# A change to a kernel

A Trainium2 kernel in raw Bass. Each change is traced through the code before it is run; then its result is given, and at the end why.

## The inputs

From the reference program:

~~~python
D_MODEL = 1024
BATCH = 1
SEQ = 512
DEPTH = 1
GRID_W = 64
CTX_LEN = 256
N_BRANCH = 4
BR_W = D_MODEL // 2
RWKV_HS = 64
RWKV_H = BR_W // RWKV_HS
RWKV_W_LORA = 64
RWKV_A_LORA = 64
RWKV_G_LORA = 128
RWKV_GN_EPS = 64e-5
L2_EPS = 1e-12
CONV_K = 31
LRU_BLOCKS = 8
LRU_BS = BR_W // LRU_BLOCKS
LRU_CONV = 4
LRU_C = 8.0
RET_H = 4
RET_DK = 64
RET_DV = BR_W // RET_H
RET_CHUNK = 128
ROPE_BASE = 10000.0
N_EXPERTS = 32
N_GROUPS = 4
EXPERTS_PER_GROUP = N_EXPERTS // N_GROUPS
TOP_K = 2
D_EXPERT = D_MODEL // 2
MOE_BLOCK = 128
RMS_EPS = 1e-6
LN_EPS = 1e-5
F32 = jnp.float32
RWKV_COLS = (('r', BR_W), ('k', BR_W), ('v', BR_W), ('wlo0', RWKV_W_LORA), ('wlo1', RWKV_W_LORA),
             ('alo0', RWKV_A_LORA), ('alo1', RWKV_A_LORA), ('glo', RWKV_G_LORA))
RWKV_WIDTH = 3 * BR_W + 2 * RWKV_W_LORA + 2 * RWKV_A_LORA + RWKV_G_LORA
IN_WIDTH = RWKV_WIDTH + 4 * BR_W + 2 * RET_H * RET_DK + 2 * BR_W + N_BRANCH * D_MODEL
kernel_name = 'hybrid_flow_backbone_block'
~~~

The reference program's inputs, by name, type and shape:

~~~text
x: float32 [1, 512, 1024]
c: float32 [1, 1024]
ctx: float32 [1, 256, 1024]
c_ctx: float32 [1024]
w_ada: float32 [1, 1024, 6144]
b_ada: float32 [1, 6144]
norm1_g: float32 [1, 1024]
norm2_g: float32 [1, 1024]
w_in: float32 [1, 1024, 9600]
b_merge: float32 [1, 4096]
rwkv_mu_prev: float32 [1, 1920]
rwkv_mu_next: float32 [1, 1920]
rwkv_w0: float32 [1, 2, 512]
rwkv_w2: float32 [1, 2, 64, 512]
rwkv_a0: float32 [1, 2, 512]
rwkv_a2: float32 [1, 2, 64, 512]
rwkv_g2: float32 [1, 128, 512]
rwkv_k_k: float32 [1, 512]
rwkv_k_a: float32 [1, 512]
rwkv_r_k: float32 [1, 512]
rwkv_gn_g: float32 [1, 512]
rwkv_gn_b: float32 [1, 512]
rwkv_proj: float32 [1, 512, 1024]
conv_w: float32 [1, 31, 512]
conv_b: float32 [1, 512]
conv_ln_g: float32 [1, 512]
conv_ln_b: float32 [1, 512]
conv_proj: float32 [1, 512, 1024]
lru_conv_w: float32 [1, 2, 4, 512]
lru_conv_b: float32 [1, 2, 512]
lru_wr: float32 [1, 2, 8, 64, 64]
lru_br: float32 [1, 2, 512]
lru_wi: float32 [1, 2, 8, 64, 64]
lru_bi: float32 [1, 2, 512]
lru_lambda: float32 [1, 2, 512]
lru_proj: float32 [1, 512, 1024]
ret_gn_g: float32 [1, 512]
ret_gn_b: float32 [1, 512]
ret_proj: float32 [1, 512, 1024]
w_out: float32 [1, 1024, 1024]
w_router: float32 [1024, 32]
b_router: float32 [32]
e_w1: float32 [1, 32, 1024, 512]
e_w3: float32 [1, 32, 1024, 512]
e_w2: float32 [1, 32, 512, 1024]
final_g: float32 [1024]
~~~

## The kernel

This version passes the check below. Parts that the changes do not touch are left out, as marked.

~~~python
from contextlib import ExitStack
import numpy as np
import concourse.bass as bass
from concourse import mybir
F32 = mybir.dt.float32
I32 = mybir.dt.int32
U32 = mybir.dt.uint32
BF16 = mybir.dt.bfloat16
ALU = mybir.AluOpType
ACT = mybir.ActivationFunctionType
AX = mybir.AxisListType.X
P = 128
D = 1024
KT = D // P
CTX, LAT = 256, 512
# ... lines 16 to 23 left out
HT = HALF // P
# ... lines 25 to 30 left out
CONV_K = 31
LOGW = -float(np.exp(-0.5))
GW = 256
RSLOT = 4
SLOTW = KT * GW
C_R, C_K, C_V, C_LORA = 0, 512, 1024, 1536
C_CVAL, C_CGATE, C_LX, C_LG = 1920, 2432, 2944, 3456
# ... lines 38 to 40 left out
        self.eng, self.sem, self.base, self.k = eng, sem, 0, 0
# ... lines 42 to 52 left out
class Arena:
    def __init__(self, sb, at, end):
        self.sb, self.at, self.end = sb, at, end
    def take(self, *shape):
        n = int(np.prod(shape))
        a = self.sb[:, self.at:self.at + n]
        self.at += n
        assert self.at <= self.end, (self.at, self.end)
        if len(shape) == 2:
            a = a.rearrange("p (a b) -> p a b", a=shape[0])
        if len(shape) == 3:
            a = a.rearrange("p (a b c) -> p a b c", a=shape[0], b=shape[1])
        return a
def shape_constants():
# ... lines 67 to 83 left out
    at, off = {}, 0
    for n in names:
        at[n] = (off, c[n].shape[1])
# ... lines 87 to 120 left out
def place_rows():
    at, n = {}, 0
    for name, k in ROWS:
        if n % P + k > P:
            n = (n // P + 1) * P
        at[name] = n
        n += k
# ... lines 128 to 140 stand in the diff
    for m in range(KT):
        for h in range(2):
            g.append(("merge%d" % (2 * m + h),
                      [("w_in", C_MERGE + (2 * h + b) * D + m * P, P, b * P) for b in range(2)], 2))
# ... lines 145 to 150 stand in the diff
_n = 0
for _g in GROUPS:
    TILE0[_g[0]] = _n
# ... lines 154 to 157 left out
CLEARED = {"rows": 0, "zeros": 1, "lora": 2, "raw": 4, "lx": 6, "u": 7, "wb": 8}
TURNED = {"rows": 0, "x": 1, "v": 1 + KT, "z": 7 + KT, "h2": 7 + KT + BT}
class Kernel:
    def __init__(self, nc, ctx, ins, out):
        self.nc, self.ctx, self.ins, self.out = nc, ctx, ins, out
        words = 53100
        self.sb = ctx.enter_context(nc.sbuf_tensor("arena", [P, words], F32))
        self.bank = [ctx.enter_context(nc.psum_tensor("bank%d" % b, [P, 512], F32))[:, :] for b in range(8)]
# ... lines 166 to 171 left out
        self.silu_c = a.take(KT, 2)
# ... lines 173 to 183 left out
        self.mod_dram = dram("mod_rows", (1, 6 * D), F32)
# ... lines 185 to 187 left out
    def sem(self, name):
        if name not in self.sems:
            self.sems[name] = self.ctx.enter_context(self.nc.semaphore(name))
        return self.sems[name]
# ... lines 192 to 194 left out
    def col(self, name, j, n=1):
        r = ROWAT[name] + j
        return self.cols[:, r // P, r % P:r % P + n]
    def region(self, at=None):
        return Arena(self.sb, self.free if at is None else at, self.words)
    def slot(self, name, w=GW):
        return self.ring[:, GIDX[name] % RSLOT, :].rearrange("p (k n) -> p k n", k=KT)[:, :, 0:w]
    def await_weights(self, eng, name):
        n = GIDX[name]
        total = sum(16 * len(GROUPS[g][1]) for g in range(n % RSLOT, n + 1, RSLOT))
        eng.wait_ge(self.sem("weights%d" % (n % RSLOT)), total)
def bc(ap, shape):
    return ap.to_broadcast(shape)
def weights_sync(k, sp, first, last):
    for n in range(first, last):
        name, loads, _ = GROUPS[n]
        if n >= RSLOT:
            old = GROUPS[n - RSLOT]
            sp.wait_ge(k.sem("tile_done"), TILE0[old[0]] + old[2])
        for src, col, w, at in loads:
            view = k.ins[src][0].rearrange("(k p) n -> p k n", p=P)[:, :, col:col + w]
            dst = k.ring[:, n % RSLOT, :].rearrange("p (k n) -> p k n", k=KT)[:, :, at:at + w]
            sp.dma_start(dst, view).then_inc(k.sem("weights%d" % (n % RSLOT)), 16)
class Stage1:
    def __init__(self, k):
# ... lines 220 to 227 stand in the diff
        self.rs = k.small[:, 8:8 + NCH]
    def sync(self, sp):
        k = self.k
        sp.wait_ge(k.sem("cleared"), 1)
        sp.dma_start(k.const, k.ins["const_tables"]).then_inc(k.sem("const_in"), 16)
        n = 0
        for name, cnt in ROWS:
# ... lines 235 to 237 left out
                src = src.rearrange("%s -> (%s)" % (" ".join(names), " ".join(names)))
# ... lines 239 to 253 stand in the diff
        sp.dma_start(k.list_dram.rearrange("(p b) a -> p (b a)", p=P),
                     k.zeros[:, 0:NPAIR].bitcast(I32)).then_inc(k.sem("rows_zeroed"), 16)
        weights_sync(k, sp, GIDX["v1"], WLAST)
    def tensor(self, pe):
        k = self.k
        pe.wait_ge(k.sem("const_in"), 16)
        pe.wait_ge(k.sem("rows_in"), 16 * (len(ROWS) + 1))
        pe.wait_ge(k.sem("cleared"), 1)
        for t in range(NROWT):
# ... lines 263 to 269 stand in the diff
            ins = pe.matmul(k.bank[7][:, 2 * j:2 * j + 2], self.mod[0:2, j * P:(j + 1) * P], k.c("ident")[0:2, 0:2],
# ... lines 271 to 273 left out
        for d in range(KT):
            if d >= 2:
                pe.wait_ge(k.sem("h_ready"), 2 * (d - 1))
# ... lines 277 to 280 left out
                pe.transpose(ctx[:, t * P:(t + 1) * P], self.X[:, t, d * P:(d + 1) * P], k.c("ident"))
# ... lines 282 to 289 stand in the diff
        if n >= 2:
            pe.wait_ge(k.sem("tile_free"), n - 1)
        w = k.slot("ada%d" % n)
        bank = k.bank[2 * (n % 2)]
        for kt in range(KT):
            pe.matmul(bank[0:2, 0:GW], k.silu_c[:, kt, :], w[:, kt, :], start=(kt == 0), stop=False)
        pe.matmul(bank[0:2, 0:GW], k.c("ones")[0:1, 0:2], self.bada[0:1, n * GW:(n + 1) * GW],
                  start=False, stop=True).then_inc(k.sem("tile_done"), 1)
    def scalar(self, act):
        k = self.k
        act.wait_ge(k.sem("cols_ready"), 1)
        act.activation(k.silu_c[:, :, 0], k.col("c", 0, 8), ACT.Silu).then_inc(k.sem("silu_ready"), 1)
        act.activation(k.silu_c[:, :, 1], k.col("c_ctx", 0, 8), ACT.Silu).then_inc(k.sem("silu_ready"), 1)
        act.wait_ge(k.sem("x_in"), 32)
        for t in range(NCH):
            if t:
                act.wait_ge(k.sem("squared"), t)
# ... lines 307 to 313 stand in the diff
        k = self.k
# ... lines 315 to 318 left out
        dve.tensor_scalar(self.ss, self.ss, 1.0 / D, 1e-6, ALU.mult, ALU.add).then_inc(k.sem("variance"), 1)
# ... lines 320 to 329 left out
        for d in range(KT):
            dve.wait_ge(k.sem("turned"), TURNED["x"] + d + 1)
            dve.tensor_scalar(k.hT[:, d, 0:CTX], k.bank[6 + d % 2][:, 0:CTX], k.modA[:, d, 1:2], k.modc[:, d, 1:2],
                              ALU.mult, ALU.add).then_inc(k.sem("h_ready"), 1)
            dve.tensor_scalar(k.hT[:, d, CTX:TOK], k.bank[4 + d % 2], k.modA[:, d, 0:1], k.modc[:, d, 0:1],
                              ALU.mult, ALU.add).then_inc(k.sem("h_ready"), 1)
    def gpsimd(self, pool):
        k = self.k
        pool.memset(self.rows, 0.0).then_inc(k.sem("cleared"), 1)
        pool.memset(k.zeros, 0.0).then_inc(k.sem("cleared"), 1)
def project(k, pe, name, j, ctx, w=P):
    T = TILE0[name] + j
    if j == 0:
        k.await_weights(pe, name)
    pe.wait_ge(k.sem("tile_free"), T - 1)
    wt = k.slot(name)
    lat, cb = k.bank[2 * (T % 2)], k.bank[2 * (T % 2) + 1]
    for kt in range(KT):
        lhs = wt[:, kt, j * P:(j + 1) * P]
        if ctx:
            pe.matmul(cb[:, 0:CTX], lhs, k.hT[:, kt, 0:CTX], start=(kt == 0), stop=(kt == KT - 1))
        last = pe.matmul(lat[:, 0:LAT], lhs, k.hT[:, kt, CTX:TOK], start=(kt == 0), stop=(kt == KT - 1))
    last.then_inc(k.sem("tile_done"), 1)
# ... lines 353 to 359 stand in the diff
    return slice(at, at + n) if isinstance(at, int) else bass.ds(at, n)
class Stage2:
    def __init__(self, k):
        self.k = k
        a = k.region()
        self.R = a.take(HT, LAT)
        self.KK = a.take(HT, TOK)
        self.B = [a.take(HT, TOK) for d in range(2)]
        self.KD = [a.take(HT, TOK) for d in range(2)]
# ... lines 369 to 374 stand in the diff
        self.kac = a.take(4)
        self.Y = k.Ar.rearrange("p a b -> p (a b)").rearrange("p (a b) -> p a b", a=LCH)
        at = a.at
        self.st = []
        for d in range(2):
            s = {}
            if d == 0:
                at = a.at
# ... lines 383 to 396 left out
        self.lw, self.at = b.take(2, TOK), b.take(2, TOK)
# ... lines 398 to 412 left out
    def await_state(self, eng, d, g, i):
# ... lines 414 to 420 stand in the diff
        pool.wait_ge(k.sem("cleared"), CLEARED["lora"] + 2)
        for g in range(2):
# ... lines 423 to 432 left out
            ins.then_inc(k.sem("cleared"), 1)
# ... lines 434 to 442 left out
        pool.dma_start(self.gng, k.ins["rwkv_gn_g"].to_broadcast([P, BW])).then_inc(k.sem("gn_in"), 16)
        pool.dma_start(self.gnb, k.ins["rwkv_gn_b"].to_broadcast([P, BW])).then_inc(k.sem("gn_in"), 16)
    def chunk(self, d, i, lat):
        return i if d == 0 else i * -1 + (NCH + CCH - 1 if lat else CCH - 1)
    def tensor(self, pe):
        k = self.k
        for g in range(2):
            if g:
                self.loops_done(pe, g)
            else:
                pe.wait_ge(k.sem("h_ready"), 2 * KT)
                project(k, pe, "lora0", 0, True)
                project(k, pe, "lora0", 1, True)
                project(k, pe, "lora1", 0, False)
            for j in range(HT):
                project(k, pe, "r%d" % g, j, False)
# ... lines 459 to 471 stand in the diff
                                       self.VT[:, j, t * P:(t + 1) * P], k.c("ident"))
# ... lines 473 to 478 stand in the diff
                    ins = pe.matmul(k.bank[3][:, o:o + 2], self.SQ[:, j, CTX + c * P:CTX + (c + 1) * P], k.c("head2"),
# ... lines 480 to 483 left out
            for q in range(8):
# ... lines 485 to 489 left out
                w, src = (self.a2, self.alo) if isa else (self.w2, self.wlo)
# ... lines 491 to 497 stand in the diff
        pe.wait_ge(k.sem("lora_ready"), 2)
# ... lines 499 to 501 left out
        for j in range(BT):
            pe.wait_ge(k.sem("z_ready"), LCH)
# ... lines 504 to 509 stand in the diff
        k = self.k
# ... lines 511 to 577 left out
        for d in range(2):
            s = self.st[d]
            pe.wait_ge(k.sem("u_copied"), 2 * it + d + 1)
            if lat:
                for h in range(GH):
                    o, hv = banks[d][1][:, h * HS:(h + 1) * HS], slice(h * HS, (h + 1) * HS)
                    pe.matmul(o, s["ARall"][:, h, 1, :], s["S0"][:, h // 2, :], start=True, stop=False)
                    pe.matmul(o, s["LR"][:, h, 1, :], s["U"][:, hv], start=False, stop=False)
                    ins = pe.matmul(o, s["MK"][:, h, 1, :], s["Vc"][:, hv], start=False, stop=True)
                ins.then_inc(k.sem("y_done"), 1)
            for j in range(HT):
                for x, (a, v) in enumerate(((0, s["U"]), (1, s["Vc"]))):
                    for par in range(2):
                        hv = slice((2 * j + par) * HS, (2 * j + par + 1) * HS)
                        ins = pe.matmul(banks[d][0][HS * par:HS * par + HS, j * HS:(j + 1) * HS], s["tok"][:, a, hv], v[:, hv],
                                        start=(x == 0), stop=(x == 1))
# ... lines 594 to 600 stand in the diff
            act.wait_ge(k.sem("cleared"), CLEARED["raw"] + g + 1)
            tiles = ([("lora0", 0, 1), ("lora0", 1, 1), ("lora1", 0, 0)] if g == 0 else [])
# ... lines 603 to 609 stand in the diff
                raw = self.raw[:, n % 2, :]
# ... lines 611 to 616 stand in the diff
                act.activation(self.glo, self.glo, ACT.Sigmoid).then_inc(k.sem("lora_ready"), 1)
            for j in range(HT):
                act.wait_ge(k.sem("variance"), NORM["kk"] + HT * g + j + 1)
                act.activation(self.cs[:, j, :], self.cs[:, j, :], ACT.Sqrt).then_inc(k.sem("root"), 1)
            for t in range(3):
                act.wait_ge(k.sem("turned"), TURNED["v"] + 3 * g + t + 1)
                act.activation(self.V[:, 2 * t:2 * t + 2, g * HALF:(g + 1) * HALF],
                               k.bank[t].rearrange("p (a b) -> p a b", a=2), ACT.Copy).then_inc(k.sem("v_copied"), 1)
            for q in range(8):
# ... lines 626 to 628 left out
                    act.wait_ge(k.sem("unit_used"), 4 * g + q // 2 - 1)
                dst = (self.at if isa else self.lw)[:, q // 2 % 2, :]
# ... lines 631 to 636 stand in the diff
            self.chunk_loops(act, lambda i, lat, nxt, nlat: self.chunk_scalar(act, g, i, lat, nxt, nlat))
        act.wait_ge(k.sem("variance"), NORM["gn"] + 1)
        rstd = self.rstd.rearrange("p a b -> p (a b)")
        act.activation(rstd, rstd, ACT.Sqrt).then_inc(k.sem("root"), 1)
        for j in range(BT):
            act.wait_ge(k.sem("turned"), TURNED["z"] + j + 1)
            act.activation(k.Ar[:, j, :], k.bank[4 + j], ACT.Copy).then_inc(k.sem("rwkv_out"), 1)
# ... lines 644 to 648 left out
    def chunk_scalar(self, act, g, i, lat, nxt, nlat):
        k = self.k
        it = NCH * g + i
        for d in range(2):
            s = self.st[d]
            act.wait_ge(k.sem("tok_done"), 2 * it + d + 1)
            act.activation(s["tok"].rearrange("p a b -> p (a b)"), k.bank[4 * d], ACT.Copy).then_inc(k.sem("tok_copied"), 1)
        for d in range(2):
            s = self.st[d]
            act.wait_ge(k.sem("rhs_done"), 2 * it + d + 1)
            act.activation(s["rhs"], k.bank[4 * d][:, 0:HALF], ACT.Copy).then_inc(k.sem("rhs_copied"), 1)
        for l in range(7):
            for d in range(2):
# ... lines 662 to 665 left out
                act.activation(s["XT"], k.bank[4 * d + 3].rearrange("p (a b) -> p a b", a=GH), ACT.Copy).then_inc(k.sem("x_copied%d" % d), 1)
# ... lines 667 to 680 left out
        for d in range(2):
            s = self.st[d]
            act.wait_ge(k.sem("u_done"), 2 * it + d + 1)
            act.activation(s["U"], k.bank[4 * d][:, 0:HALF], ACT.Copy, scale=-1.0).then_inc(k.sem("u_copied"), 1)
# ... lines 685 to 691 stand in the diff
        for dst, o, w in parts:
            link.step(dve.tensor_scalar(dst, raw[:, o:o + w], self.mu0[:, mu:mu + 1], None, ALU.mult))
        link.wait()
        for dst, o, w in parts:
            link.step(dve.scalar_tensor_tensor(dst, raw[:, o - 1:o - 1 + w], k.col("rwkv_mu_prev", mu), dst, ALU.mult, ALU.add))
        link.wait()
        for dst, o, w in parts:
            ins = dve.scalar_tensor_tensor(dst, raw[:, o + 1:o + 1 + w], k.col("rwkv_mu_next", mu), dst, ALU.mult, ALU.add)
            if o == RAW_C:
                link.step(ins)
        ins.then_inc(k.sem("mixed"), 1)
        link.wait()
# ... lines 704 to 710 stand in the diff
        for d in range(2):
            dve.memset(self.Y[:, d * HT:(d + 1) * HT, :], 0.0).then_inc(k.sem("y_added%d" % d), 1)
        for g in range(2):
            if g == 0:
                self.mix(dve, link, "lora0", 0, 12, self.wlo[:, 0:CTX], self.wlo[:, CTX:TOK])
                self.mix(dve, link, "lora0", 1, 13, self.alo[:, 0:CTX], self.alo[:, CTX:TOK])
# ... lines 717 to 851 left out
UW = LAT + CONV_K - 1
LP = 3
LXW = LP + CTX + LP + LAT + LP
# ... lines 855 to 860 stand in the diff
        a = k.region()
        k.Ac, k.Al, k.At = a.take(BT, LAT), a.take(BT, LAT), a.take(BT, LAT)
        k.free3 = a.at
        conv_at = a.at
        self.U, self.acc, self.sq = a.take(BT, UW), a.take(BT, LAT), a.take(BT, LAT)
        self.crs = a.take(LAT)
        lru_at = a.at
# ... lines 868 to 882 left out
    def gpsimd(self, pool):
# ... lines 884 to 888 left out
        ins.then_inc(k.sem("cleared"), 1)
        for j in range(BT):
            pool.memset(self.U[:, j, 0:CONV_K // 2], 0.0)
            ins = pool.memset(self.U[:, j, UW - CONV_K // 2:UW], 0.0)
        ins.then_inc(k.sem("cleared"), 1)
        pool.memset(self.WB, 0.0).then_inc(k.sem("cleared"), 1)
        pool.wait_ge(k.sem("cleared"), CLEARED["wb"] + 1)
# ... lines 896 to 902 left out
    TAIL = ([("qk%d" % (n // 2), n % 2) for n in range(4)] + [("rv%d" % (n // NCH), n % NCH) for n in range(2 * NCH)]
# ... lines 904 to 912 stand in the diff
            project(k, pe, "lg%d" % (n // 2), n % 2, False)
        pe.wait_ge(k.sem("rwkv_out"), BT)
        pe.wait_ge(k.sem("wb_in"), 64)
        for n, (name, j) in enumerate(self.TAIL):
# ... lines 917 to 920 left out
            else:
                project(k, pe, name, j, name == "qk1")
# ... lines 923 to 932 left out
        pe.wait_ge(k.sem("tile_free"), TILE0["merge0"])
# ... lines 934 to 959 left out
        ins = pe.matmul(k.bank[6 + h % 2], self.V[:, jt, h * P:(h + 1) * P], self.att[:, n % 2, :],
                        start=(jt == 0), stop=(jt == NCH - 1))
# ... lines 962 to 970 left out
    def values(self, pe, name, t):
        k = self.k
        T, lat, _ = tile_banks(k, name, t)
        if t == 0:
            k.await_weights(pe, name)
        pe.wait_ge(k.sem("tile_free"), T - 1)
        for kt in range(KT):
            ins = pe.matmul(lat[:, 0:GW], k.hT[:, kt, t * P:(t + 1) * P], k.slot(name)[:, kt, :], start=(kt == 0),
                            stop=(kt == KT - 1))
        ins.then_inc(k.sem("tile_done"), 1)
    def gates(self, pe, u):
# ... lines 982 to 984 left out
        for w in range(2):
# ... lines 986 to 988 left out
            pe.matmul(k.bank[5 + 2 * w][:, 0:CTX], lhs, self.xc[:, d, 0:CTX], start=True, stop=True)
# ... lines 990 to 1005 stand in the diff
            act.activation(self.LX[:, n, LP:LP + CTX], cb[:, 0:CTX], ACT.Copy)
            act.activation(self.LX[:, n, 2 * LP + CTX:2 * LP + CTX + LAT], lat, ACT.Copy).then_inc(k.sem("tile_free"), 1)
        for n in range(4):
            T, lat, _ = tile_banks(k, "lg%d" % (n // 2), n % 2)
            act.wait_ge(k.sem("tile_done"), T + 1)
            act.activation(k.Al[:, n, :], lat, ACT.Gelu_apprx_tanh).then_inc(k.sem("tile_free"), 1)
        act.activation(self.lam[:, 0, :], k.col("lru_lambda", 0, 8), ACT.Abs).then_inc(k.sem("lam_abs"), 1)
        act.wait_ge(k.sem("lam_abs"), 1)
        act.activation(self.lam[:, 1, :], self.lam[:, 0, :], ACT.Exp, scale=-1.0).then_inc(k.sem("lam_exp"), 1)
        for n, (name, j) in enumerate(self.TAIL):
            T, lat, cb = tile_banks(k, name, j)
            if n % 2 == 0 and n < 16:
                self.gate_scalar(act, n // 2)
            act.wait_ge(k.sem("tile_done"), T + 1)
# ... lines 1020 to 1028 left out
            ins.then_inc(k.sem("tile_free"), 1)
# ... lines 1030 to 1034 left out
        for j in range(BT):
            act.wait_ge(k.sem("conv_normed"), j + 1)
            act.activation(k.Ac[:, j, :], self.acc[:, j, :], ACT.Silu, bias=k.col("conv_ln_b", j),
                           scale=k.col("conv_ln_g", j)).then_inc(k.sem("conv_out"), 1)
        act.wait_ge(k.sem("conv_out"), BT)
        for h in range(4):
# ... lines 1041 to 1043 left out
            act.activation(self.O[:, h % 2, :], k.bank[6 + h % 2], ACT.Copy).then_inc(k.sem("o_copied"), 1)
# ... lines 1045 to 1048 left out
    def gate_scalar(self, act, u):
# ... lines 1050 to 1052 left out
        for w, (g, name) in enumerate(((gr, "lru_br"), (gi, "lru_bi"))):
# ... lines 1054 to 1058 left out
            act.activation(g[:, XL:XW], k.bank[4 + 2 * w], ACT.Sigmoid, bias=bias).then_inc(k.sem("gate_read"), 1)
# ... lines 1060 to 1070 left out
    def vector(self, dve, link):
# ... lines 1072 to 1083 left out
        link(dve.tensor_tensor(lam[:, 3, :], lam[:, 3, :], lam[:, 1, :], ALU.mult))
        link(dve.tensor_scalar(lam[:, 0, :], k.col("lru_lambda", 0, 8), -1.0, 0.0, ALU.mult, ALU.max))
# ... lines 1086 to 1102 stand in the diff
            dve.scalar_tensor_tensor(self.acc[:, j, :], k.bank[4], -1.0 / BW, self.acc[:, j, :], ALU.mult,
                                     ALU.add).then_inc(k.sem("centred"), 1)
# ... lines 1105 to 1145 left out
    def conv_taps(self, dve, link, lo, hi):
        k = self.k
        for n in range(lo, hi):
            j, t = n // CONV_K, n % CONV_K
            x, w = self.U[:, j, t:t + LAT], k.col("conv_w", t * BT + j)
            if t == 0:
                link(dve.tensor_scalar(self.acc[:, j, :], x, w, k.col("conv_b", j), ALU.mult, ALU.add))
            elif t < CONV_K - 1:
                link(dve.scalar_tensor_tensor(self.acc[:, j, :], x, w, self.acc[:, j, :], ALU.mult, ALU.add))
            else:
                dve.scalar_tensor_tensor(self.acc[:, j, :], x, w, self.acc[:, j, :], ALU.mult,
                                         ALU.add).then_inc(k.sem("conv_done"), 1)
    def lru_conv(self, dve, link, u):
# ... lines 1159 to 1161 left out
        dve.wait_ge(k.sem("tile_free"), TILE0["lx0"] + j + 1)
# ... lines 1163 to 1174 left out
    def lru_unit(self, dve, link, u):
# ... lines 1176 to 1202 left out
        if d:
            link(dve.tensor_tensor(self.tmp[:, 0:LAT], self.xc[:, 0, XL:XW], self.xc[:, 1, XL:XW], ALU.add))
            dve.wait_ge(k.sem("tile_free"), TILE0["lg0"] + j + 1)
            dve.tensor_tensor(k.Al[:, j, :], k.Al[:, j, :], self.tmp[:, 0:LAT], ALU.mult).then_inc(k.sem("lru_out"), 1)
# ... lines 1207 to 1213 left out
class Stage4:
    def __init__(self, k):
        self.k = k
        a = Arena(k.sb, k.words - 10600, k.words)
        self.X1 = k.X1 = a.take(LCH, D)
        self.mod = k.mod = a.take(4, D)
        self.fg = k.fg = a.take(D)
        k.slot_f, k.slot_i, k.wt = a.take(2, LCH), a.take(2, LCH), a.take(2, LCH)
        self.wr = a.take(KT, NE)
        self.br = a.take(NE)
        self.r = [a.take(LCH, NE) for n in range(5)]
        top = k.words - 10600
        b = Arena(k.sb, k.free3, top)
        self.mixed = b.take(KT, LAT)
        self.PRflat = b.take(2 * 4 * BT * P)
# ... lines 1229 to 1234 stand in the diff
        k.we = {name: [r.take(*((DE // P, D) if name == "w2" else (KT, DE))) for u in range(2)] for name, r in k.we.items()}
        c = Arena(k.sb, k.free3, top)
        self.H2 = c.take(LCH, D)
        self.H2T = c.take(KT, LAT)
        c = Arena(k.sb, k.free, top)
# ... lines 1240 to 1244 left out
        self.v1, self.v2 = c.take(LCH), c.take(LCH)
# ... lines 1246 to 1249 left out
        self.row = c.take(4, NE)
# ... lines 1251 to 1253 left out
    def sync(self, sp):
# ... lines 1255 to 1266 left out
        for n in range(D // GW):
            name, loads, _ = GROUPS[GIDX["out%d" % n]]
            old = GROUPS[GIDX[name] - RSLOT]
            sp.wait_ge(k.sem("tile_done"), TILE0[old[0]] + old[2])
            src, col, w, at = loads[0]
            sp.dma_start(k.slot(name), k.ins[src][0].rearrange("(k p) n -> p k n", p=P)[:, :, col:col + w])\
                .then_inc(k.sem("weights%d" % (GIDX[name] % RSLOT)), 16)
        sp.wait_ge(k.sem("tile_done"), NTILES)
# ... lines 1275 to 1278 left out
    def load_merge(self, sp, m, par):
        k = self.k
        static = isinstance(m, int)
        for h in range(2):
            slot = (GIDX["merge0"] + 2 * (par if not static else m) + h) % RSLOT
            for b in range(2):
                base = C_MERGE + (2 * h + b) * D
                cols = slice(base + m * P, base + m * P + P) if static else bass.ds(m * P + base, P)
                sp.dma_start(k.ring[:, slot, :].rearrange("p (k n) -> p k n", k=KT)[:, :, b * P:(b + 1) * P],
                             k.ins["w_in"][0].rearrange("(k p) n -> p k n", p=P)[:, :, cols])\
                    .then_inc(k.sem("weights%d" % slot), 16)
# ... lines 1290 to 1298 left out
    def gpsimd(self, pool):
# ... lines 1300 to 1310 stand in the diff
                pool.wait_ge(k.sem("slots_ready"), 2)
# ... lines 1312 to 1314 left out
    def tensor(self, pe):
        k = self.k
        A = (k.Ar, k.Ac, k.Al, k.At)
        pe.wait_ge(k.sem("tile_free"), T_MERGE)
# ... lines 1319 to 1321 left out
        g0 = GIDX["merge0"]
        with pe.Fori(0, 4) as i:
            for u in range(2):
                for b in range(4):
                    g = g0 + 2 * u + b // 2
                    if b % 2 == 0:
                        before = sum(16 * len(GROUPS[x][1]) for x in range(g % RSLOT, g + 1, RSLOT))
                        pe.wait_ge(k.sem("weights%d" % (g % RSLOT)), i * 32 + before)
                    q = 4 * u + b
                    pe.wait_ge(k.sem("tile_free"), i * 8 + (T_MERGE + q - 3))
# ... lines 1332 to 1335 left out
                    ins.then_inc(k.sem("tile_done"), 1)
# ... lines 1337 to 1344 left out
        pe.wait_ge(k.sem("tile_free"), T_OUT)
        for n in range(D // GW):
            name = "out%d" % n
            k.await_weights(pe, name)
            for t in range(LCH):
# ... lines 1350 to 1355 left out
                ins.then_inc(k.sem("tile_done"), 1)
# ... lines 1357 to 1363 left out
        pe.wait_ge(k.sem("h2t_copied"), KT)
# ... lines 1365 to 1379 left out
    def scalar(self, act):
        k = self.k
        with act.Fori(0, 4) as i:
            for u in range(2):
                for b in range(4):
                    q = 4 * u + b
                    act.wait_ge(k.sem("tile_done"), i * 8 + (T_MERGE + q + 1))
                    act.wait_ge(k.sem("mix_step"), i * 8 + (q + 1))
                    act.activation(self.gs[:, q % 4, :], k.bank[q % 4], ACT.Sigmoid,
                                   bias=self.bmerge(i, u, b)).then_inc(k.sem("tile_free"), 1)
# ... lines 1390 to 1396 left out
        for d in range(KT):
            act.wait_ge(k.sem("turned"), TURNED["h2"] + d + 1)
            act.activation(self.H2T[:, d, :], k.bank[4 + d % 2], ACT.Copy).then_inc(k.sem("h2t_copied"), 1)
        act.wait_ge(k.sem("logits"), 1)
        act.activation(self.r[0], k.bank[6][:, 0:LCH * NE].rearrange("p (a b) -> p a b", a=LCH), ACT.Sigmoid).then_inc(k.sem("affinity"), 1)
# ... lines 1402 to 1404 left out
    def vector(self, dve, link):
        k = self.k
        dve.memset(k.small[:, 90:91], 0.0).then_inc(k.sem("mix_step"), 4)
        with dve.Fori(0, 4) as i:
            for u in range(2):
                for b in range(4):
                    q = 4 * u + b
                    dve.wait_ge(k.sem("tile_free"), i * 8 + (T_MERGE + q + 1))
                    dve.wait_ge(k.sem("proj_done"), i * 8 + (q + 1))
                    gs, pr = self.gs[:, q % 4, :], k.bank[4 + q % 4]
                    m = self.mixed[:, bass.ds(i * 2 + u, 1), :].rearrange("p a b -> p (a b)")
                    if b == 0:
                        dve.tensor_tensor(m, gs, pr, ALU.mult).then_inc(k.sem("mix_step"), 1)
                    else:
                        dve.wait_ge(k.sem("mix_step"), i * 8 + (q + 4))
                        dve.tensor_tensor(self.tmp, gs, pr, ALU.mult).then_inc(k.sem("mix_part"), 1)
# ... lines 1421 to 1427 stand in the diff
                dve.wait_ge(k.sem("tile_done"), T_OUT + q + 1)
                cols = slice(n * GW, (n + 1) * GW)
                dve.tensor_tensor(self.tmp[:, (q % 2) * GW:(q % 2 + 1) * GW], k.bank[q % 4][:, 0:GW], self.mod[:, 0, cols],
                                  ALU.mult).then_inc(k.sem("out_read"), 1)
                dve.wait_ge(k.sem("out_read"), q + 1)
                dve.tensor_tensor(self.X1[:, t, cols], self.X1[:, t, cols], self.tmp[:, (q % 2) * GW:(q % 2 + 1) * GW],
                                  ALU.add).then_inc(k.sem("x1_ready"), 1)
        link(dve.scalar_tensor_tensor(self.mod[:, 2, :], self.mod[:, 2, :], 1.0, self.n2, ALU.add, ALU.mult))
        dve.wait_ge(k.sem("squared"), SQUARED["norm2"] + LCH)
        dve.tensor_scalar(self.ss, self.ss, 1.0 / D, 1e-6, ALU.mult, ALU.add).then_inc(k.sem("variance"), 1)
        dve.wait_ge(k.sem("root"), NORM["norm2"] + 1)
        link(dve.reciprocal(self.rs, self.rs))
        for t in range(LCH):
            link(dve.scalar_tensor_tensor(self.H2[:, t, :], self.X1[:, t, :], self.rs[:, t:t + 1], self.mod[:, 2, :], ALU.mult, ALU.mult))
            dve.tensor_tensor(self.H2[:, t, :], self.H2[:, t, :], self.mod[:, 1, :], ALU.add).then_inc(k.sem("h2_ready"), 1)
# ... lines 1443 to 1451 left out
    def route(self, dve, link):
# ... lines 1453 to 1517 left out
        dve.tensor_copy(k.npair.bitcast(I32), self.v1[:, 0:1]).then_inc(k.sem("slots_ready"), 1)
class Stage5:
# ... lines 1520 to 1576 left out
        bank, ident = k.bank, k.c("ident")
# ... lines 1578 to 1607 left out
    def scalar(self, act):
# ... lines 1609 to 1611 left out
        with act.Fori(0, n) as i:
# ... lines 1613 to 1616 left out
            act.activation(self.y[:, 0:512], k.bank[5], ACT.Copy).then_inc(k.sem("ye_act"), 1)
# ... lines 1618 to 1621 left out
        act.activation(self.sil[:, 0:1], k.c("ones")[:, 0:1], ACT.Copy).then_inc(k.sem("rows_stored"), 1)
# ... lines 1623 to 1629 left out
    def vector(self, dve, link):
# ... lines 1631 to 1657 left out
        dve.tensor_scalar(self.ss, self.ss, 1.0 / D, 1e-6, ALU.mult, ALU.add).then_inc(k.sem("variance"), 1)
# ... lines 1659 to 1663 left out
WLAST = GIDX["merge0"]
def STAGES(k):
    return [Stage1(k), Stage2(k), Stage3(k), Stage4(k), Stage5(k)]
SEMS = [
    "tile_done",
# ... lines 1669 to 1672 left out
    "cleared",
# ... lines 1674 to 1684 stand in the diff
    "modc_ready",
# ... lines 1686 to 1698 left out
    "mixed",
# ... lines 1700 to 1704 left out
    "v_copied",
# ... lines 1706 to 1711 stand in the diff
    "y_added1",
# ... lines 1713 to 1763 left out
    "h2_out",
# ... lines 1765 to 1770 stand in the diff
    "out_read",
# ... lines 1772 to 1812 left out
def backbone_block(nc, ins, out):
    with ExitStack() as ctx:
# ... lines 1815 to 1820 left out
        def _(sp):
# ... lines 1822 to 1825 left out
        def _(pool):
# ... lines 1827 to 1830 left out
        def _(pe):
# ... lines 1832 to 1835 left out
        def _(act):
# ... lines 1837 to 1840 left out
        def _(dve):
# ... lines 1842 to 1849 left out
    arrays, ins = {}, {}
# ... lines 1851 to 1860 left out
~~~

## The check

Each version is built for the chip and then run in the instruction-level simulator with its race detector on. The run must end, and the outputs must be finite and agree with the reference within bounds. A version can fail by a data race, a semaphore race, a deadlock, NaN or inf, wrong values, a read of memory that it has not written, or a refusal by the build. The simulator fills memory that was never written with NaN and refuses most reads of bytes that still belong to an earlier tile.

## Change 1, to the kernel above

~~~diff
--- before.py
+++ after.py
@@ -128,13 +128,18 @@
     return at, (n + P - 1) // P
 ROWAT, NROWT = place_rows()
 def weight_groups():
-    g = [("ada%d" % n, [("w_ada", n * GW, GW, 0)], 1) for n in range(6 * D // GW)]
+    ada = [("ada%d" % n, [("w_ada", n * GW, GW, 0)], 1) for n in range(6 * D // GW)]
+    g = ada[0:NADA]
     g.append(("lora0", [("w_in", C_LORA, GW, 0)], 2))
     g.append(("lora1", [("w_in", C_LORA + GW, P, 0)], 1))
     for h in range(2):
         for name, col in (("r", C_R), ("k", C_K), ("v", C_V)):
             g.append((name + str(h), [("w_in", col + h * HALF, HALF, 0)], HT))
-    for name, col in (("cval", C_CVAL), ("cgate", C_CGATE), ("lx", C_LX), ("lg", C_LG),
+        g += ada[NADA * (h + 1):NADA * (h + 2)]
+    for h in range(2):
+        for name, col in (("cval", C_CVAL), ("cgate", C_CGATE)):
+            g.append((name + str(h), [("w_in", col + h * GW, GW, 0)], 2))
+    for name, col in (("lx", C_LX), ("lg", C_LG),
                       ("qk", C_Q), ("rv", C_RV), ("rg", C_RG)):
         for h in range(2):
             g.append((name + str(h), [("w_in", col + h * GW, GW, 0)], NCH if name == "rv" else 2))
@@ -145,6 +150,7 @@
     for n in range(D // GW):
         g.append(("out%d" % n, [("w_out", n * GW, GW, 0)], LCH))
     return g
+NADA = 2 * D // GW
 GROUPS = weight_groups()
 GIDX = {g[0]: n for n, g in enumerate(GROUPS)}
 TILE0 = {}
@@ -220,8 +226,8 @@
         self.k = k
         a = k.region()
         self.X = a.take(NCH, D)
-        self.mod = a.take(6 * D)
-        self.bada = a.take(6 * D)
+        self.mod = a.take(2 * D)
+        self.bada = a.take(2 * D)
         self.rows = a.take(NROWT, P)
         self.sq = a.take(D)
         self.ss = k.small[:, 0:NCH]
@@ -239,15 +245,11 @@
             t = r // P
             sp.dma_start(self.rows[r % P:r % P + cnt, t, :], src.rearrange("(j p) -> j p", p=P)).then_inc(k.sem("rows_in"), 16)
             n += 1
-        sp.dma_start(self.bada[0:1, :], k.ins["b_ada"]).then_inc(k.sem("rows_in"), 16)
+        sp.dma_start(self.bada[0:1, :], k.ins["b_ada"][:, 0:2 * D]).then_inc(k.sem("rows_in"), 16)
         weights_sync(k, sp, 0, RSLOT)
         sp.dma_start(self.X[:, 0:CCH, :], k.ins["ctx"][0].rearrange("(t p) d -> p t d", p=P)).then_inc(k.sem("x_in"), 16)
         sp.dma_start(self.X[:, CCH:NCH, :], k.ins["x"][0].rearrange("(t p) d -> p t d", p=P)).then_inc(k.sem("x_in"), 16)
-        weights_sync(k, sp, RSLOT, GIDX["lora0"])
-        sp.wait_ge(k.sem("tile_free"), TILE0["lora0"])
-        sp.dma_start(k.mod_dram, self.mod[0:1, :]).then_inc(k.sem("mod_out"), 16)
-        sp.wait_ge(k.sem("mod_out"), 16)
-        weights_sync(k, sp, GIDX["lora0"], GIDX["v1"])
+        weights_sync(k, sp, RSLOT, GIDX["v1"])
         sp.wait_ge(k.sem("cleared"), 2)
         sp.dma_start(k.y_dram.rearrange("(p b) (q n) -> p (b q) n", p=P, n=GW),
                      bc(k.zeros.unsqueeze(1), [P, NPAIR * D // GW, GW])).then_inc(k.sem("rows_zeroed"), 16)
@@ -263,7 +265,7 @@
             ins = pe.transpose(k.bank[7][:, t * P:(t + 1) * P], self.rows[:, t, :], k.c("ident"))
         ins.then_inc(k.sem("turned"), 1)
         pe.wait_ge(k.sem("silu_ready"), 2)
-        for n in range(8):
+        for n in range(NADA):
             self.ada(pe, n)
         pe.wait_ge(k.sem("tile_free"), 8)
         for j in range(16):
@@ -282,8 +284,6 @@
             for t in range(LCH):
                 ins = pe.transpose(lat[:, t * P:(t + 1) * P], self.X[:, CCH + t, d * P:(d + 1) * P], k.c("ident"))
             ins.then_inc(k.sem("turned"), 1)
-        for n in range(8, 24):
-            self.ada(pe, n)
     def ada(self, pe, n):
         k = self.k
         k.await_weights(pe, "ada%d" % n)
@@ -307,7 +307,7 @@
             act.activation(self.sq, self.X[:, t, :], ACT.Square, accum_out=self.ss[:, t:t + 1]).then_inc(k.sem("squared"), 1)
         act.wait_ge(k.sem("variance"), 1)
         act.activation(self.rs, self.ss, ACT.Sqrt).then_inc(k.sem("root"), 1)
-        for n in range(24):
+        for n in range(NADA):
             act.wait_ge(k.sem("tile_done"), n + 1)
             act.activation(self.mod[0:2, n * GW:(n + 1) * GW], k.bank[2 * (n % 2)][0:2, 0:GW], ACT.Copy).then_inc(k.sem("tile_free"), 1)
     def vector(self, dve, link):
@@ -353,7 +353,8 @@
 def tile_banks(k, name, j):
     T = TILE0[name] + j
     return T, k.bank[2 * (T % 2)], k.bank[2 * (T % 2) + 1]
-T_LORA = TILE0["lora0"]
+def mix_count(name, j):
+    return TILE0[name] + j - TILE0["lora0"] - (NADA if name[-1] == "1" and name[0] in "rkv" else 0)
 RAWW = 1 + CTX + 1 + LAT + 1
 RAW_C, RAW_L = 1, 2 + CTX
 def span(at, n):
@@ -369,6 +370,7 @@
         self.C = [a.take(HT, NCH * (P + 1)) for d in range(2)]
         self.V = a.take(NCH, BW)
         self.bonus = a.take(LCH, 8)
+        self.row = a.take(GW)
         self.wlo, self.alo, self.glo = a.take(TOK), a.take(TOK), a.take(LAT)
         self.w2, self.a2, self.g2 = a.take(2, HALF), a.take(2, HALF), a.take(BW)
         self.mu0 = a.take(15)
@@ -414,7 +416,7 @@
         eng.wait_ge(self.k.sem("state_new%d" % d), (NCH + 1) * g + 1 + i)
     def gpsimd(self, pool):
         k = self.k
-        pool.wait_ge(k.sem("mod_out"), 16)
+        pool.wait_ge(k.sem("h_ready"), 2 * KT)
         pool.dma_start(self.g2, k.ins["rwkv_g2"][0]).then_inc(k.sem("lora_w_in"), 16)
         pool.memset(self.w2, 0.0).then_inc(k.sem("cleared"), 1)
         pool.memset(self.a2, 0.0).then_inc(k.sem("cleared"), 1)
@@ -459,13 +461,15 @@
             for n in "kv":
                 for j in range(HT):
                     project(k, pe, n + str(g), j, True)
+            pe.wait_ge(k.sem("tile_free"), TILE0["v%d" % g] + HT)
+            for m in range(3):
+                self.ada(pe, g, m, 3)
             for j in range(HT):
                 pe.wait_ge(k.sem("kk_squared"), HT * g + j + 1)
                 pe.matmul(k.bank[4 + 2 * j][:, 0:CTX], k.c("bones"), self.SQ[:, j, 0:CTX], start=True, stop=True)
                 pe.matmul(k.bank[5 + 2 * j], k.c("bones"), self.SQ[:, j, CTX:TOK], start=True,
                           stop=True).then_inc(k.sem("kk_summed"), 1)
-            pe.wait_ge(k.sem("tile_free"), TILE0["v%d" % g] + HT)
-            pe.wait_ge(k.sem("mixed"), TILE0["v%d" % g] + HT - T_LORA)
+            pe.wait_ge(k.sem("mixed"), mix_count("v%d" % g, HT))
             for t in range(NCH):
                 for j in range(HT):
                     ins = pe.transpose(k.bank[t // 2][:, (t % 2) * HALF + j * P:(t % 2) * HALF + (j + 1) * P],
@@ -473,6 +477,7 @@
                 if t % 2:
                     ins.then_inc(k.sem("turned"), 1)
             pe.wait_ge(k.sem("rk_ready"), HT * (g + 1))
+            pe.wait_ge(k.sem("tile_free"), TILE0["ada%d" % (NADA * (g + 1))] + 3)
             for c in range(LCH):
                 for j in range(HT):
                     o = (c * HT + j) * 2
@@ -491,7 +496,12 @@
                 wd = w[:, d, j * P:(j + 1) * P]
                 pe.matmul(k.bank[4 + 2 * (q % 2)][:, 0:CTX], wd, src[:, 0:CTX], start=True, stop=True)
                 pe.matmul(k.bank[5 + 2 * (q % 2)], wd, src[:, CTX:TOK], start=True, stop=True).then_inc(k.sem("unit_mm"), 1)
+                if 1 <= q < NADA - 2:
+                    if q == 1:
+                        pe.wait_ge(k.sem("v_copied"), 3 * g + 1)
+                    self.ada(pe, g, q + 2, 0)
             pe.wait_ge(k.sem("v_copied"), 3 * (g + 1))
+            pe.wait_ge(k.sem("tile_free"), TILE0["ada%d" % (NADA * (g + 1))] + NADA)
             pe.wait_ge(k.sem("bonus_copied"), g + 1)
             pe.wait_ge(k.sem("unit_half"), 8 * (g + 1))
             self.chunk_loops(pe, lambda i, lat, nxt, nlat: self.chunk_tensor(pe, g, i, lat))
@@ -504,6 +514,25 @@
             for c in range(LCH):
                 ins = pe.transpose(k.bank[4 + j][:, c * P:(c + 1) * P], self.Z[:, c, j * P:(j + 1) * P], k.c("ident"))
             ins.then_inc(k.sem("turned"), 1)
+    def ada(self, pe, g, m, bank):
+        k = self.k
+        name = "ada%d" % (NADA * (g + 1) + m)
+        T = TILE0[name]
+        k.await_weights(pe, name)
+        pe.wait_ge(k.sem("tile_free"), T)
+        for kt in range(KT):
+            ins = pe.matmul(k.bank[bank][0:1, 0:GW], k.silu_c[:, kt, 0:1], k.slot(name)[:, kt, :], start=(kt == 0),
+                            stop=(kt == KT - 1))
+        ins.then_inc(k.sem("tile_done"), 1)
+    def ada_out(self, act, g, m, bank):
+        k = self.k
+        n = NADA * (g + 1) + m
+        act.wait_ge(k.sem("tile_done"), TILE0["ada%d" % n] + 1)
+        if n > NADA:
+            act.wait_ge(k.sem("mod_out"), 16 * (n - NADA))
+        act.activation(self.row[0:1, :], k.bank[bank][0:1, 0:GW], ACT.Copy).then_inc(k.sem("tile_free"), 1)
+        act.wait_ge(k.sem("tile_free"), TILE0["ada%d" % n] + 1)
+        act.dma_start(k.mod_dram[:, n * GW:(n + 1) * GW], self.row[0:1, :]).then_inc(k.sem("mod_out"), 16)
     def score_count(self, g, i, lat):
         return 4 * (NCH * g + i)
     def chunk_tensor(self, pe, g, i, lat):
@@ -594,7 +623,7 @@
             ins.then_inc(k.sem("state_grown"), 1)
     def scalar(self, act):
         k = self.k
-        act.wait_ge(k.sem("mod_out"), 16)
+        act.wait_ge(k.sem("h_ready"), 2 * KT)
         for g in range(2):
             if g:
                 self.loops_done(act, g)
@@ -603,7 +632,7 @@
             tiles += [("r%d" % g, j, 0) for j in range(HT)] + [(n + str(g), j, 1) for n in "kv" for j in range(HT)]
             for name, j, ctx in tiles:
                 T, lat, cb = tile_banks(k, name, j)
-                n = T - T_LORA
+                n = mix_count(name, j)
                 act.wait_ge(k.sem("tile_done"), T + 1)
                 if n >= 2:
                     act.wait_ge(k.sem("mixed"), n - 1)
@@ -611,6 +640,8 @@
                 if ctx:
                     act.activation(raw[:, RAW_C:RAW_C + CTX], cb[:, 0:CTX], ACT.Copy)
                 act.activation(raw[:, RAW_L:RAW_L + LAT], lat, ACT.Copy).then_inc(k.sem("tile_free"), 1)
+            for m in range(3):
+                self.ada_out(act, g, m, 3)
             if g == 0:
                 act.wait_ge(k.sem("mixed"), 3)
                 act.activation(self.wlo, self.wlo, ACT.Tanh).then_inc(k.sem("lora_ready"), 1)
@@ -631,6 +662,8 @@
                 bias = k.col("rwkv_a0" if isa else "rwkv_w0", 4 * d + HT * g + j)
                 act.activation(dst[:, 0:CTX], k.bank[4 + 2 * (q % 2)][:, 0:CTX], ACT.Sigmoid, bias=bias)
                 act.activation(dst[:, CTX:TOK], k.bank[5 + 2 * (q % 2)], ACT.Sigmoid, bias=bias).then_inc(k.sem("unit_half"), 1)
+                if 1 <= q < NADA - 2:
+                    self.ada_out(act, g, q + 2, 0)
             act.wait_ge(k.sem("unit_used"), 4 * (g + 1))
             for d in range(2):
                 self.exps(act, d, g, 0, False)
@@ -685,7 +718,7 @@
     def mix(self, dve, link, name, j, mu, dst_ctx, dst_lat):
         k = self.k
         T = TILE0[name] + j
-        n = T - T_LORA
+        n = mix_count(name, j)
         raw = self.raw[:, n % 2, :]
         dve.wait_ge(k.sem("tile_free"), T + 1)
         parts = ([(dst_ctx, RAW_C, CTX)] if dst_ctx is not None else []) + [(dst_lat, RAW_L, LAT)]
@@ -704,7 +737,7 @@
         dve.wait_ge(k.sem("mixed"), n + 1)
     def vector(self, dve, link):
         k = self.k
-        dve.wait_ge(k.sem("mod_out"), 16)
+        dve.wait_ge(k.sem("h_ready"), 2 * KT)
         link(dve.tensor_tensor(self.mu0, k.col("rwkv_mu_prev", 0, 15), k.col("rwkv_mu_next", 0, 15), ALU.add))
         link(dve.tensor_scalar(self.mu0, self.mu0, -1.0, 1.0, ALU.mult, ALU.add))
         link(dve.tensor_scalar(self.kac, k.col("rwkv_k_a", 0, 4), -1.0, 1.0, ALU.mult, ALU.add))
@@ -855,6 +888,7 @@
 XW = CTX + LP + LAT
 XL = CTX + LP
 NT_CONV = BT * CONV_K
+EARLY = 2
 class Stage3:
     def __init__(self, k):
         self.k = k
@@ -904,9 +938,10 @@
             + [("rg%d" % (n // 2), n % 2) for n in range(4)])
     def tensor(self, pe):
         k = self.k
-        for name in ("cval", "cgate"):
-            for n in range(4):
-                project(k, pe, "%s%d" % (name, n // 2), n % 2, False)
+        for h in range(2):
+            for name in ("cval", "cgate"):
+                for j in range(2):
+                    project(k, pe, name + str(h), j, False)
         for n in range(4):
             project(k, pe, "lx%d" % (n // 2), n % 2, True)
         for n in range(4):
@@ -990,16 +1025,18 @@
             pe.matmul(k.bank[4 + 2 * w], lhs, self.xc[:, d, XL:XW], start=True, stop=True).then_inc(k.sem("gate_mm"), 1)
     def scalar(self, act):
         k = self.k
+        act.wait_ge(k.sem("mod_out"), 16 * 2 * NADA)
         act.wait_ge(k.sem("cleared"), CLEARED["u"] + 1)
         act.wait_ge(k.sem("cleared"), CLEARED["lx"] + 1)
-        for n in range(4):
-            T, lat, _ = tile_banks(k, "cval%d" % (n // 2), n % 2)
-            act.wait_ge(k.sem("tile_done"), T + 1)
-            act.activation(self.U[:, n, CONV_K // 2:CONV_K // 2 + LAT], lat, ACT.Copy).then_inc(k.sem("tile_free"), 1)
-        for n in range(4):
-            T, lat, _ = tile_banks(k, "cgate%d" % (n // 2), n % 2)
-            act.wait_ge(k.sem("tile_done"), T + 1)
-            act.activation(k.Ac[:, n, :], lat, ACT.Sigmoid).then_inc(k.sem("tile_free"), 1)
+        for h in range(2):
+            for j in range(2):
+                T, lat, _ = tile_banks(k, "cval%d" % h, j)
+                act.wait_ge(k.sem("tile_done"), T + 1)
+                act.activation(self.U[:, 2 * h + j, CONV_K // 2:CONV_K // 2 + LAT], lat, ACT.Copy).then_inc(k.sem("tile_free"), 1)
+            for j in range(2):
+                T, lat, _ = tile_banks(k, "cgate%d" % h, j)
+                act.wait_ge(k.sem("tile_done"), T + 1)
+                act.activation(k.Ac[:, 2 * h + j, :], lat, ACT.Sigmoid).then_inc(k.sem("tile_free"), 1)
         for n in range(4):
             T, lat, cb = tile_banks(k, "lx%d" % (n // 2), n % 2)
             act.wait_ge(k.sem("tile_done"), T + 1)
@@ -1086,17 +1123,20 @@
         link(dve.scalar_tensor_tensor(lam[:, 3, :], lam[:, 3, :], 2.0, lam[:, 0, :], ALU.mult, ALU.add))
         link(dve.tensor_scalar(lam[:, 4, :], lam[:, 3, :], -8.0, None, ALU.mult))
         dve.tensor_scalar(lam[:, 5, :], lam[:, 3, :], 8.0, None, ALU.mult).then_inc(k.sem("lam_ready"), 1)
+        dve.wait_ge(k.sem("cleared"), CLEARED["u"] + 1)
         for j in range(BT):
-            dve.wait_ge(k.sem("tile_free"), TILE0["cgate0"] + j + 1)
+            dve.wait_ge(k.sem("tile_free"), TILE0["cgate%d" % (j // 2)] + j % 2 + 1)
             u = self.U[:, j, CONV_K // 2:CONV_K // 2 + LAT]
             link(dve.tensor_tensor(u, u, k.Ac[:, j, :], ALU.mult))
+            if j < EARLY:
+                self.conv_taps(dve, link, j * CONV_K, (j + 1) * CONV_K)
         dve.wait_ge(k.sem("cleared"), CLEARED["lx"] + 1)
-        dve.wait_ge(k.sem("cleared"), CLEARED["u"] + 1)
         for u in range(8):
             if u % 2 == 0:
                 self.lru_conv(dve, link, u)
                 self.lru_conv(dve, link, u + 1)
-            self.conv_taps(dve, link, u * NT_CONV // 8, (u + 1) * NT_CONV // 8)
+            left = NT_CONV - EARLY * CONV_K
+            self.conv_taps(dve, link, EARLY * CONV_K + u * left // 8, EARLY * CONV_K + (u + 1) * left // 8)
             self.lru_unit(dve, link, u)
         dve.wait_ge(k.sem("mean_summed"), 1)
         for j in range(BT):
@@ -1229,6 +1269,7 @@
         self.gs = b.take(4, LAT)
         self.tmp = b.take(LAT)
         self.n2 = b.take(D)
+        self.bada = Arena(k.sb, b.at, top).take(4, D)
         self.sqbuf = b.take(D)
         k.we = {"w3": Arena(k.sb, k.ring_at, k.free), "w1": Arena(k.sb, k.ring_at + RSLOT * SLOTW, k.free),
                 "w2": Arena(k.sb, k.free3 + 2 * LCH * D, top)}
@@ -1300,11 +1341,15 @@
         k = self.k
         pool.wait_ge(k.sem("ret_out"), 4)
         pool.dma_start(self.X1, k.ins["x"][0].rearrange("(t p) d -> p t d", p=P)).then_inc(k.sem("x1_in"), 16)
+        pool.wait_ge(k.sem("mod_out"), 16 * 2 * NADA)
         pool.dma_start(self.mod, k.mod_dram[:, 2 * D:6 * D].rearrange("a (r n) -> a r n", r=4).to_broadcast([P, 4, D])).then_inc(k.sem("x1_in"), 16)
         pool.dma_start(self.fg, k.ins["final_g"].rearrange("(a n) -> a n", a=1).to_broadcast([P, D])).then_inc(k.sem("x1_in"), 16)
         pool.dma_start(self.n2, k.ins["norm2_g"].to_broadcast([P, D])).then_inc(k.sem("x1_in"), 16)
         pool.dma_start(self.br, k.ins["b_router"].rearrange("(a n) -> a n", a=1).to_broadcast([P, NE])).then_inc(k.sem("x1_in"), 16)
         pool.dma_start(self.wr, k.ins["w_router"].rearrange("(k p) n -> p k n", p=P)).then_inc(k.sem("x1_in"), 16)
+        pool.dma_start(self.bada, k.ins["b_ada"][:, 2 * D:6 * D].rearrange("a (r n) -> a r n", r=4).to_broadcast([P, 4, D])).then_inc(k.sem("x1_in"), 16)
+        pool.wait_ge(k.sem("x1_in"), 112)
+        pool.tensor_tensor(self.mod, self.mod, self.bada, ALU.add).then_inc(k.sem("mod_ready"), 1)
         pool.wait_ge(k.sem("rows_zeroed"), 32)
         for t in range(LCH):
             for q in range(2):
@@ -1421,7 +1466,8 @@
                         dve.wait_ge(k.sem("mix_part"), i * 6 + (3 * u + b))
                         dve.tensor_tensor(m, m, self.tmp, ALU.add).then_inc(k.sem("mix_step"), 1)
         dve.wait_ge(k.sem("mix_step"), 36)
-        dve.wait_ge(k.sem("x1_in"), 96)
+        dve.wait_ge(k.sem("x1_in"), 112)
+        dve.wait_ge(k.sem("mod_ready"), 1)
         for n in range(D // GW):
             for t in range(LCH):
                 q = n * LCH + t
@@ -1674,11 +1720,10 @@
     "const_in",
     "rows_in",
     "x_in",
-    "tile_free",
-    "mod_out",
     "rows_zeroed",
     "turned",
     "silu_ready",
+    "tile_free",
     "modc_done",
     "x_scaled",
     "h_ready",
@@ -1706,6 +1751,7 @@
     "bonus_copied",
     "gates_done",
     "z_ready",
+    "mod_out",
     "chunk_ops",
     "rho_made",
     "y_added0",
@@ -1765,6 +1811,7 @@
     "proj_in0",
     "proj_in1",
     "x1_in",
+    "mod_ready",
     "slots_ready",
     "list_out",
     "mix_step",
~~~

### Trace

1. The hunks in order:
 - `weight_groups`: ada0-7 first, ada8-15 after v0, ada16-23 after v1, cval and cgate interleaved by half; `NADA = 8`.
 - Stage1: `mod` and `bada` shrink to 2*D, the `mod_out` store goes, and the PE and ScalarE ada loops run 8 times.
 - `mix_count` replaces `T - T_LORA`.
 - Stage2: `row`, first waits now `h_ready`, `ada` in bank 3 (m 0-2) and bank 0 (m 3-7), `ada_out` with a ScalarE DMA.
 - Stage3: cval/cgate order, a `mod_out` wait, early conv taps.
 - Stage4: `bada` buffer, seventh `x1_in` DMA, Pool add, `mod_ready`.
 - SEMS: two names move, one is added.

2. Numbering. `NADA` is assigned before `GROUPS = weight_groups()` runs. Groups: ada0-7 = 0-7, lora 8-9, r0 k0 v0 = 10-12, ada8-15 = 13-20, r1 k1 v1 = 21-23, ada16-23 = 24-31, cval0 = 32. Tiles: lora0 8, lora1 10, r0 11, k0 13, v0 15, ada8 17-24, r1 25, k1 27, v1 29, ada16 31-38, cval0 39. Totals are unchanged, so merge slots and T_MERGE keep their values. `mix_count`: v0 end 15+2-8 = 9; r1 0 gives 25-8-8 = 9. The count continues; "lora1" starts with "l" and is not shifted.

3. Does the weight ring stall? Group 13 reuses slot 1 after lora1: `tile_done` 11. `await_weights` for ada8 sums groups 1, 5, 9, 13 = 64. Group 21 (r1) needs ada12 done (tile 21), which PE makes before r1. v1 (23) follows the zeroing DMA, gated only by `cleared` 2. Loads follow PE consumption order; no cycle.

4. Stage1 with 8 adas fills columns 0-2047, exactly the 16 blocks the PE transposes read. Is the `mod_out` wait missed as a release of Stage1's memory? `h_ready` 16 comes after the last `turned`, hence after the transposes of X; `rows`, `bada` and `mod` were read earlier on PE, whose matmuls the Trainium skill's TensorE page says complete in program order. ScalarE's writes to `mod` precede `tile_free` 8, for which PE waits. The new waits cover every printed reader.

5. Stage2, g=0. PE waits `tile_free` 17, then m=0: T=17, bank 3, `tile_done` 18. ScalarE copies to `row`, `tile_free` 18, waits for it, issues the DMA. m=1: PE waits 18; ScalarE waits `mod_out` 16 before rewriting `row`. m=2 ends at `tile_free` 20. Each copy waits for all earlier DMAs (n=16 waits 128, n=23 waits 240), so one DMA at most is in flight and no partial count can satisfy a wait. The PSUM page's collision rule concerns bank 3: the `head2` matmuls into bank 3 wait `TILE0["ada8"]+3` = 20. That closes.

6. Bank 0: ada m=3 after q=1 waits `v_copied` 3g+1, so bank 0's V copy is finished; copies from banks 1 and 2 touch other banks. The loop `1 <= q < 6` gives m = 3..7, five tiles on both PE and ScalarE. At q=2 PE's ada waits `tile_free` 21, made by ScalarE after its q=1 activations, whose `unit_mm` PE already issued. After the loop PE waits 25 before chunks use bank 0. For g=1: 31, bank 3, end 39. The operand `silu_c[:, kt, 0:1]` is a 128-row stationary column and the output is [1,256]; `silu_c` is a persistent buffer.

7. Does PE's earlier `tile_free` 17 wait close a loop before the kk matmuls? The copy of v0 tile 1 has n=8 and waits `mixed` 7, meaning k0 tile 1 is mixed. VectorE mixing k needs only raw copies already made. A cycle would need VectorE to wait for `kk_summed` between k tiles 0 and 1; that order is in left-out lines and cannot be settled. If kk follows both k mixes, even before v is mixed, 17 is reached. ScalarE's roots come after the three `ada_out`, whose PE matmuls precede the kk matmuls, so that side is acyclic.

8. `row` sits at 1024+1536+3072+3072+3096+3072+32 = 14904 words past `k.free`. Stage3's buffers from `lru_at` (12920) may cover it. ScalarE waits `mod_out` 256 before any Stage3 write. VectorE's writes based on projected tiles follow ScalarE. Pool's clearing of LX has its wait and address in left-out lines; whether it meets the last `row` DMA unordered cannot be shown. That DMA was issued before the whole second chunk loop.

9. Stage3. PE and ScalarE share the order cval0, cgate0, cval1, cgate1, the order of GROUPS. VectorE waits `TILE0["cgate%d"]+j%2+1`; U's earlier copy is on the same ScalarE queue. Early taps read U's margins: the `CLEARED["u"]+1` = 8 wait now stands before the loop, and the product is linked. Remaining taps: left = 62, from 62 to 62+62 = 124, covering n 62..123 once. Each `conv_done` still fires at t=30. `acc` is distinct from the lru buffers.

10. Stage4. `bada` begins at free3 + 4096+4096+2048+512+1024 = free3+11776 and ends at 15872. The passing code's w2 arena needs free3+8192+8192 = 16384 below `top`, so space holds. It overlaps `sqbuf` (norm2 squares, after x1) and w2. `n2` lies in w2's range too and is read by VectorE after `mod_ready`, so w2's load must already wait past that. `bada` is written after `ret_out` 4, like `n2` next to it.

11. `x1_in`: X1, mod, fg, n2, br, wr, bada = 7 x 16 = 112, and both waits use 112. Pool's fp32 SBUF add is legal; GpSimd's ban on PSUM does not concern it. Pool waits `mod_out` 256 before reading mod_dram columns 2D-6D, written by n = 8..23. VectorE waits `mod_ready` before `mod[:, 0]`. Row 0 of silu is c, as the old `mod[0:1]`, and the bias is added once. Values match.

12. Weighing: every printed chain closes. The riskiest new access is the reuse of `row` under its DMA, closed by `act.wait_ge(k.sem("mod_out"), 16 * (n - NADA))` and the Stage3 wait. The remaining doubts, VectorE's kk order and Pool's LX wait, lie in left-out lines. The forecast is a pass.

Verdict before the run: it passes the check (chance of passing: 75 in 100).

### Result

The version passed the check.

## Why change 1 passed

A near version failed with a data race:

~~~text
RaceCondition: Single-core race (core 0)
WRITE(arena) without proper synchronization with prior op READ(arena) that updates mod_out to 256, but this WRITE only waited on mod_out >= 240. The prior op is SDMA packets on HWDGE queue of Activation (qActDynamicHW) engines 0 (#15 on engine 0).
Prior Instruction I-5379 : ACT DMACopy wait:S[tile_free]>=39 out=[dt.float32@mod_rows_set+5888:[[256, 1], [1, 256]]] in=[dt.float32@arena_set+34702:[[53100, 1], [1, 256]]] queue=qActDynamicHW mode=Copy oob_is_err=True cce_op=AluOpType.bypass single_packet=False ant_dge_precooked=True  update:S[mod_out]+=16
[cut]
~~~

From that version to this one:

~~~diff
--- before.py
+++ after.py
@@ -1026,4 +1026,5 @@
     def scalar(self, act):
         k = self.k
+        act.wait_ge(k.sem("mod_out"), 16 * 2 * NADA)
         act.wait_ge(k.sem("cleared"), CLEARED["u"] + 1)
         act.wait_ge(k.sem("cleared"), CLEARED["lx"] + 1)
~~~

The easiest place to break is the end of Stage2. `self.row` is overwritten for each modulation tile, and each tile leaves by a DMA issued on ScalarE's queue. Inside `ada_out` every later copy is guarded by `act.wait_ge(k.sem("mod_out"), 16 * (n - NADA))`. For n = 23 that waits 240, so it covers DMAs 8 to 22. The DMA for n = 23 raises `mod_out` to 256, and no later copy into `row` waits for it.

Stage3 lays new buffers over this arena. Its first ScalarE line, `act.wait_ge(k.sem("mod_out"), 16 * 2 * NADA)`, waits 256.

The near version differs by that one line. Its message names the ScalarE DMA that waited `tile_free` 39 and wrote `mod_rows_set+5888` = 23 × 256, the n = 23 store. Its READ of the arena raises `mod_out` to 256, while a later WRITE had waited only for 240. The message is cut before the writer; likely it is a Stage3 write by ScalarE, or one ordered behind it, since adding a wait on ScalarE cured it.

The rule is in the message, and the DMA page gives the ground: only the full increment shows that a DMA has finished. The long second chunk loop gives no such order.

The trace in hindsight. Step 8 decided it, with step 5: waits of 240 for the last copy and 256 before Stage3's ScalarE writes. The near version's message confirms that the arena bytes of `row` are written again, which step 8 left at "may cover it". Three points rested on left-out lines: VectorE's kk order in step 7, Pool's clearing of LX in step 8, and w2's load in step 10. The clean run reports no deadlock and no race there in the simulator; it does not print those lines or settle the chip.

To carry over. When a buffer is drained by a DMA after each refill and its memory is later laid out anew, check that the first new writer waits for the last DMA's full count, since the refill's own wait stops one DMA short.
